# A change to a kernel

A Trainium2 kernel in raw Bass. Each change is traced through the code before it is run; then its result is given, and at the end why.

## The inputs

From the reference program:

~~~python
D_MODEL = 2048
BATCH = 1
SEQ = 1024
DEPTH = 1
RET_HEADS = 4
RET_DK = 128
RET_DV = 256
RET_WIDTH = RET_HEADS * RET_DV
HG_HEADS = 8
HG_DK = 128
HG_DV = 128
HG_WIDTH = HG_HEADS * HG_DV
MIX_WIDTH = RET_WIDTH + HG_WIDTH
RET_CHUNK = 128
HG_CHUNK = 64
ROPE_BASE = 10000.0
EPS = 1e-6
ALPHA = (2.0 * DEPTH) ** 0.25
BETA = (8.0 * DEPTH) ** -0.25
RET_LOG2_DECAY = tuple(5.0 + 7.0 * h / (RET_HEADS - 1) for h in range(RET_HEADS))
SPLITS = (RET_HEADS * RET_DK, RET_HEADS * RET_DK, RET_WIDTH, RET_WIDTH,
          HG_HEADS * HG_DK, HG_HEADS * HG_DK, HG_WIDTH, HG_WIDTH)
IN_WIDTH = sum(SPLITS)
SPLIT_POINTS = [int(v) for v in np.cumsum(SPLITS)[:-1]]
kernel_name = "hymba_retnet_hgrn2_deepnorm_adaln"
_drawn_inputs = setup_inputs
def setup_inputs(seed: int = 0) -> dict:
    key = jax.random.key(seed)
    ks = jax.random.split(key, 12)
    f32 = jnp.float32
    x = jax.random.normal(ks[0], (BATCH, SEQ, D_MODEL), f32)
    c = jax.random.normal(ks[1], (BATCH, D_MODEL), f32)
    offset = jax.random.randint(ks[2], (BATCH, 1), 0, 1024, dtype=jnp.int32)
    positions = (offset + jnp.arange(SEQ, dtype=jnp.int32)[None, :]).astype(jnp.int32)
    w_ada = 0.5 * D_MODEL ** -0.5 * jax.random.normal(ks[3], (DEPTH, D_MODEL, 3 * D_MODEL), f32)
    b_ada = 0.01 * jax.random.normal(ks[4], (DEPTH, 3 * D_MODEL), f32)
    col_scale = jnp.asarray(np.concatenate([
        np.full(n, BETA if j in (2, 6) else 1.0, np.float32) for j, n in enumerate(SPLITS)]))
    w_in = D_MODEL ** -0.5 * jax.random.normal(ks[5], (DEPTH, D_MODEL, IN_WIDTH), f32) * col_scale
    lb_logits = 0.1 * jax.random.normal(ks[6], (DEPTH + 1, HG_HEADS * HG_DK), f32)
    hg_norm_w = 1.0 + 0.02 * jax.random.normal(ks[7], (DEPTH, HG_WIDTH), f32)
    w_out = BETA * MIX_WIDTH ** -0.5 * jax.random.normal(ks[8], (DEPTH, MIX_WIDTH, D_MODEL), f32)
    ln_w = 1.0 + 0.02 * jax.random.normal(ks[9], (DEPTH, D_MODEL), f32)
    ln_b = 0.02 * jax.random.normal(ks[10], (DEPTH, D_MODEL), f32)
    return {"x": x, "c": c, "positions": positions, "w_ada": w_ada, "b_ada": b_ada,
            "w_in": w_in, "lb_logits": lb_logits, "hg_norm_w": hg_norm_w, "w_out": w_out,
            "ln_w": ln_w, "ln_b": ln_b}
def setup_inputs(seed=0):
    import zlib
    import numpy as np
    out = dict(_drawn_inputs(seed))
    spreads = {}
    factors = {'b_ada': 8.0, 'lb_logits': 8.0, 'hg_norm_w': 8.0, 'ln_w': 2.787, 'ln_b': 2.86}
    for name, (base, spread) in spreads.items():
        noise = np.random.default_rng([zlib.crc32(name.encode()), seed]).standard_normal(out[name].shape)
        drawn = base * np.exp(spread * noise) if base else spread * noise
        out[name] = __import__('jax').numpy.asarray(drawn.astype(out[name].dtype))
    for name, factor in factors.items():
        out[name] = (out[name] * factor).astype(out[name].dtype)
    return out
~~~

## The kernel

This version passes the check below. Parts that the changes do not touch are left out, as marked.

~~~python
from contextlib import ExitStack
import numpy as np
import concourse.bass as bass
from concourse import mybir
ACT = mybir.ActivationFunctionType
ALU = mybir.AluOpType
F32 = mybir.dt.float32
F32R = mybir.dt.float32r
U8 = mybir.dt.uint8
I32 = mybir.dt.int32
ds = bass.ds
P = 128
T, D = 1024, 2048
NT, NK = T // P, D // P
# ... lines 15 to 22 left out
STEPS = 8
RING = 4
RET_PANELS = 3 * RET_HEADS
PANELS = RET_PANELS + 4 * PAIRS
BSTEPS = 16
XBUFS = 4
# ... lines 29 to 35 stand in the diff
A_NORM, A_MIX = {17: 0, 18: 1}, {25: 0, 26: 1}
B_NORM, B_MIX = {8: 0, 14: 1}, {11: 0, 14: 1}
def constants():
    i = np.arange(P)
    gamma = 1.0 - 2.0 ** -(5.0 + 7.0 * np.arange(RET_HEADS) / (RET_HEADS - 1))
    scale = float(P) ** -0.5
    diff = (i[None, :] - i[:, None]).astype(np.float64)
    decay = [np.where(diff >= 0, g ** np.maximum(diff, 0), 0.0) * scale for g in gamma]
    q_decay = [np.broadcast_to(g ** (i + 1.0) * scale, (P, P)) for g in gamma]
# ... lines 45 to 52 left out
def hymba_layer(nc, x, c, positions, w_ada, b_ada, w_in, lb_logits, hg_norm_w, w_out, ln_w, ln_b, out):
# ... lines 54 to 56 left out
    mix_hi_dram = nc.dram_tensor("mixed_hi", (NK, P, T), F32, kind="Internal").ap()
    mix_lo_dram = nc.dram_tensor("mixed_lo", (NK, P, T), F32, kind="Internal").ap()
# ... lines 59 to 79 left out
    ones, at = place("ones", at, [P, P])
    smalls_t, at = place("smalls_t", at, [P, 40])
    vecs, at = place("vecs", at, [P, 96])
    stats, at = place("stats", at, [P, 64])
# ... lines 84 to 99 left out
    tmp_s, at = place("tmp_s", at, [P, 512])
# ... lines 101 to 108 left out
    r_t, at = place("r_t", at, [P, T])
# ... lines 110 to 112 left out
    r_o, at = place("r_o", at, [P, 2, T])
# ... lines 114 to 124 left out
    g_q, at = place("g_q", A0, [P, T])
# ... lines 126 to 137 left out
    lnw_bc, lnb_bc = late[:, 0:4, 0:512], late[:, 4:8, 0:512]
    main = nc.alloc_psum_tensor("main", [P, 4, 512], F32)
    sc0 = nc.alloc_psum_tensor("sc0", [P, 512], F32)
    sc1 = nc.alloc_psum_tensor("sc1", [P, 512], F32)
    ops = nc.alloc_psum_tensor("ops", [P, 512], F32)
    aux = nc.alloc_psum_tensor("aux", [P, 512], F32)
    ctx = ExitStack()
    def sem(name):
        return ctx.enter_context(nc.semaphore(name))
# ... lines 147 to 174 left out
    rope_ready, qx_ready = sem("rope_ready"), sem("qx_ready")
    head_ready = sem("head_ready")
    logf_ready = sem("logf_ready")
    b_ready = sem("b_ready")
# ... lines 179 to 184 stand in the diff
        sem("gate_ready"), sem("silu_done"), sem("mixed_ready"), sem("mhi_ready"), sem("mlo_ready"))
    mix_stored = sem("mix_stored")
    mix_in = [sem(f"mix_in{i}") for i in range(NK - 2)]
# ... lines 188 to 195 stand in the diff
        return panel * STEPS + (k + 1), k % RING, panel * 2 + (k // RING + 1)
    def out_step(blk, k):
        return blk * BSTEPS + (PANELS * STEPS + k + 1), k % RING, blk * 4 + (PANELS * 2 + k // RING + 1)
    def ret_chunk(r, c):
# ... lines 200 to 206 left out
    def ret_norm(r, half):
        return r * 2 + half
# ... lines 209 to 214 left out
    def quarters(row):
        return row.rearrange("p (a n) -> p a n", a=4)
# ... lines 217 to 224 left out
    def _(sp):
# ... lines 226 to 228 left out
        sp.dma_start(pos_i[:], positions.to_broadcast([P, T])).then_inc(pos_in, 16)
# ... lines 230 to 256 left out
        def load_split(col, col2, kp):
            dst = w_raw[:, kp % RING, :].rearrange("p (k n) -> p k n", k=2)
            sp.dma_start(dst[:, :, 0:P], w_in_k[:, 2 * kp:2 * kp + 2, ds(col, P)]).then_inc(w_loaded[kp % RING], 16)
            sp.dma_start(dst[:, :, P:2 * P], w_in_k[:, 2 * kp:2 * kp + 2, ds(col2, P)]).then_inc(w_loaded[kp % RING], 16)
        def load_wide(col, kp):
            dst = w_raw[:, kp % RING, :].rearrange("p (k n) -> p k n", k=2)
            sp.dma_start(dst, w_in_k[:, 2 * kp:2 * kp + 2, ds(col, 2 * P)]).then_inc(w_loaded[kp % RING], 32)
# ... lines 264 to 271 left out
        for kp in range(RING):
# ... lines 273 to 297 left out
        def out_slot_free(blk, k):
            if k >= RING:
                sp.wait_ge(w_used, blk * (BSTEPS - 1) + (PANELS * (STEPS - 1) + k - RING + 1))
            elif k == RING - 1:
                sp.wait_ge(bank_done[3], blk + PANELS)
            else:
                sp.wait_ge(w_used, blk * (BSTEPS - 1) + (PANELS * (STEPS - 1) + k - RING + 2))
        def load_out(blk, nb, k):
            sp.dma_start(w_raw[:, k % RING, :], w_out_k[:, k, ds(nb * 512, 512)]).then_inc(w_loaded[k % RING], 32)
# ... lines 307 to 309 left out
        last = PANELS - 1
# ... lines 311 to 322 left out
        def out_loads(blk, nb, first_k=0):
# ... lines 324 to 331 left out
        sp.wait_ge(out_stored, 16 * NT)
        sp.wait_ge(gate_stored, 16)
    @block.tensor
    def _(pe):
        def mm(*a, **k):
            return nc.tensor.matmul(*a, skip_group_check=True, **k)
        pe.wait_ge(tables_in, 48)
        pe.wait_ge(smalls_in, 64)
        nc.tensor.transpose(sc0[:, 0:P], smalls[:], ident[:]).then_inc(smalls_turned, 1)
        for t in range(NT):
            pe.wait_ge(x_normed, t + 1)
            for b in range(4):
                if t >= 1:
                    pe.wait_ge(x_placed, 4 * (t - 1) + b + 1)
                for j in range(4):
                    k = 4 * b + j
                    last = nc.tensor.transpose(main[:, b, j * P:(j + 1) * P], x_in[t % XBUFS][:, k * P:(k + 1) * P], ident[:])
                last.then_inc(x_turned, 1)
        def mod_sums(j):
# ... lines 351 to 355 left out
            for i in range(4):
                for part in range(2):
                    last = mm((sc0, sc1)[j % 2][:, i:i + 1], ada_sum[j % 2][part][:, i * P:(i + 1) * P], ones[:, 0:1],
                              start=(i == 0 and part == 0), stop=(part == 1))
            last.then_inc(mod_done, 1)
# ... lines 361 to 363 left out
        def panel(pj, turned, hooks, first=False):
            for kp in range(STEPS):
# ... lines 366 to 371 left out
                for b in range(4):
# ... lines 373 to 375 left out
                    elif kp == 0:
                        pe.wait_ge(bank_read[b], pj)
                    for kk in range(2):
                        k = 2 * kp + kk
                        if turned:
                            cc, half = b // 2, b % 2
                            for i, (wp, hp) in enumerate(parts):
                                last = mm(main[:, b, :], w_part[wp][:, slot, kk * 256 + cc * P:kk * 256 + (cc + 1) * P],
                                          h_part[hp][:, k, half * 512:(half + 1) * 512],
                                          start=(k == 0 and i == 0), stop=(k == NK - 1 and i == 2))
                        else:
                            for ti in range(2):
                                t = 2 * b + ti
                                for i, (hp, wp) in enumerate(parts):
                                    last = mm(main[:, b, ti * 256:(ti + 1) * 256], h_part[hp][:, k, t * P:(t + 1) * P],
                                              w_part[wp][:, slot, kk * 256:(kk + 1) * 256],
                                              start=(k == 0 and i == 0 and ti == 0), stop=(k == NK - 1 and i == 2))
                    if kp == STEPS - 1:
                        last.then_inc(bank_done[b], 1)
                    elif b == 3:
                        last.then_inc(w_used, 1)
                    for hook in hooks(kp, b):
                        hook()
        def ret_score(r, c):
# ... lines 400 to 406 left out
            mm(sc0[:, 0:P], r_k[:, cs], r_q[:, cs], start=True, stop=True).then_inc(scores_done, 1)
        def ret_kt(r, c):
            cs = slice(c * P, (c + 1) * P)
            if c < 7:
                if not (isinstance(r, int) and r == 0 and c == 0):
                    pe.wait_ge(state_ready, ret_upd(r, c))
                if c == 0 and not isinstance(r, int):
                    pe.wait_ge(ssum_read, ret_norm(r, 0))
                nc.tensor.transpose(aux[:, 0:P], r_k[:, cs], ident[:]).then_inc(kt_done, 1)
        def ret_apply(r, c):
# ... lines 417 to 425 left out
            for e in range(2):
                es = slice(e * P, (e + 1) * P)
                last = mm(ops[:, es], r_v[:, c, es], at_buf[:, c % 2, :], start=True, stop=(c == 0))
                if c:
                    last = mm(ops[:, es], state[:, es], r_qx[:, c * P:(c + 1) * P], start=False, stop=True)
            last.then_inc(pv_done, 1)
            if c < 7:
                pe.wait_ge(kt_copied, ret_upd(r, c + 1))
                mm(aux[:, P:P + RET_DV], kt_buf[:, c % 2, :], r_v[:, c, :], start=True, stop=True).then_inc(kv_done, 1)
        def ret_ssum(r, half):
            pe.wait_ge(sq_ready, ret_norm(r, half + 1))
            if half == 0:
# ... lines 438 to 446 stand in the diff
                pe.wait_ge(lev_ready, n * 4 + (u + 1))
            pe.wait_ge(at_ready, hg_chunk(n, c))
# ... lines 449 to 455 stand in the diff
            u, cc = c // 2, c % 2
            if c < 7:
                pe.wait_ge(state_ready, hg_upd(n, c))
                if c == 0 or (c == 4 and side):
                    pe.wait_ge(ssum_read, hg_norm(n, c // 4))
                nc.tensor.transpose(aux[:, 0:P], lev[:, u % 2, NL, cc * P:(cc + 1) * P], ident[:]).then_inc(kt_done, 1)
        def hg_apply(n, side, c):
# ... lines 463 to 466 left out
            last = mm(ops[:, 0:P], v, at_buf[:, c % 2, :], start=True, stop=(c == 0))
            if c:
                pe.wait_ge(state_ready, hg_upd(n, c))
                last = mm(ops[:, 0:P], state[:, 0:P], qe[:, u % 2, cc * P:(cc + 1) * P], start=False, stop=True)
            last.then_inc(pv_done, 1)
            if c < 7:
                pe.wait_ge(kt_copied, hg_upd(n, c + 1))
                mm(aux[:, P:2 * P], kt_buf[:, c % 2, :], v, start=True, stop=True).then_inc(kv_done, 1)
        def hg_ssum(n, half, upd):
            pe.wait_ge(sq_ready, hg_norm(n, half + 1))
            pe.wait_ge(state_ready, upd)
            pe.wait_ge(ssum_read, hg_norm(n, half))
            mm(aux[:, :], ones[:], tmp_s[:], start=True, stop=True).then_inc(ssum_done, 1)
# ... lines 480 to 526 left out
        def gate_sums(kp, b):
            if kp == STEPS - 1 and b == 3:
                def work():
                    pe.wait_ge(gate_used, 2 * NK)
                    for j, bank in enumerate((sc0, sc1, ops, aux)):
                        last = mm(bank[:, :], ones[:], gate_sum[:, j * 512:(j + 1) * 512], start=True, stop=True)
                    last.then_inc(gate_turned, 1)
# ... lines 534 to 551 left out
        def out_block(blk, half, hooks):
            for k in range(BSTEPS):
# ... lines 554 to 562 left out
                for b in range(4):
                    if k == 0:
                        pe.wait_ge(bank_read[b], blk + PANELS)
                    t = half * 4 + b
                    for i, (hp, wp) in enumerate(parts):
                        last = mm(main[:, b, :], h_part[hp][:, k, t * P:(t + 1) * P], w_part[wp][:, slot, :],
                                  start=(k == 0 and i == 0), stop=(k == BSTEPS - 1 and i == 2))
                    if k == BSTEPS - 1:
                        last.then_inc(bank_done[b], 1)
# ... lines 572 to 582 left out
    def _(act):
        fn = nc.scalar.activation
# ... lines 585 to 630 left out
        for j in range(NK // 2):
# ... lines 632 to 634 left out
            for k in (2 * j, 2 * j + 1):
                if k >= 2:
                    act.wait_ge(h_ready, k - 1)
                fn(h_tmp[:, k % 2, :], lnx_t[:, k, :], ACT.Identity, bias=shift_t[:, k:k + 1],
                   scale=scale1_t[:, k:k + 1])
# ... lines 640 to 643 left out
        def read_banks(pj, dsts, banks):
            for b, dst in zip(banks, dsts):
                act.wait_ge(bank_done[b], pj + 1)
                fn(dst, main[:, b, :], ACT.Copy).then_inc(bank_read[b], 1)
# ... lines 648 to 676 left out
        def hg_chunk_work(n, side, c_score, c_apply, o_free=None):
# ... lines 678 to 704 left out
        def ret_after(r, kp):
            if kp in (1, 2):
                rstd_guard(r, kp - 1)
            if kp in (3, 4, 5, 6):
                i = kp - 3
                half, e = i // 2, i % 2
                hs = slice(half * 512, (half + 1) * 512)
                gate_sigmoid(ret_mix(r, half, e), ret_norm(r, 2), r_g[:, e, hs])
                mixed_hi(ret_mix(r, half, e), ret_norm(r, 2), r_o[:, e, hs])
        def rstd_guard(r, half):
# ... lines 715 to 722 left out
            fn(tmp_e[:], tmp_e[:], ACT.Exp, scale=-0.5).then_inc(rstd_ready, 1)
        def ret_head(r, first):
# ... lines 725 to 734 left out
            for kp in range(STEPS):
# ... lines 736 to 738 left out
                if first and kp == 7:
                    act.wait_ge(gate_turned, 1)
                    for j, bank in enumerate((sc0, sc1, ops, aux)):
                        last = fn(gate_out[0:1, j * 512:(j + 1) * 512], bank[0:1, :], ACT.Copy)
                    last.then_inc(gate_copied, 1)
# ... lines 744 to 753 left out
        def hg_read_qf(n, pj, first=False):
# ... lines 755 to 760 left out
            for b in (2, 3):
                hs = slice((b - 2) * 512, (b - 1) * 512)
                act.wait_ge(bank_done[b], pj + 1)
                fn(g_b[:, hs], main[:, b, :], ACT.Exp, scale=-1.0)
                fn(g_k[:, hs], main[:, b, :], ACT.Exp).then_inc(bank_read[b], 1)
            act.drain()
            fn(g_b[:], g_b[:], ACT.Ln, bias=one_t)
            fn(g_k[:], g_k[:], ACT.Ln, bias=one_t)
        def hg_log(n):
            act.drain()
# ... lines 771 to 773 left out
            act.drain()
            fn(g_b[:], g_b[:], ACT.Ln, scale=head_vecs[:, 1:2], bias=head_vecs[:, 2:3]).then_inc(logf_ready, 1)
        def hg_exps(n, u):
# ... lines 777 to 783 left out
            fn(lev[:, buf, :, :], lev[:, buf, :, :], ACT.Exp).then_inc(lev_exps, 1)
        def hg_chunks(n, side, w, score, apply, o_free):
            c_s, c_a = score.get(w), apply.get(w)
            if c_s is not None or c_a is not None:
                hg_chunk_work(n, side, c_s, c_a, o_free)
        def hg_window(n, w, gen, norm):
            if w == 1:
                hg_log(n)
            if w in norm:
                rstd_hg(n, norm[w])
            for u, at_ in gen.items():
                if at_ == w:
                    hg_exps(n, u)
        def rstd_hg(n, half):
            rstd(hg_norm(n, half), P)
        def hg_mix_work(n, side, half, norm, tail=False):
            hs = slice(half * 512, (half + 1) * 512)
            mix = hg_mix(n, half)
            gate_sigmoid(mix, norm, g_g[:, side, hs])
            if tail:
                act.wait_ge(mixed_ready, mix + 1)
                act.wait_ge(bank_done[3], PANELS)
                fn(h_hi[:, NK - 2 + side, hs], g_o[:, side, hs], ACT.Copy).then_inc(mhi_ready, 1)
# ... lines 807 to 815 left out
        def hg_read_g(pj):
            read_banks(pj, (g_g[:, 1, 0:512], g_g[:, 1, 512:T]), (2, 3))
        def pair(p, first):
            base = 4 * p + RET_PANELS
            for kp in range(STEPS):
# ... lines 821 to 828 left out
                else:
                    hg_chunks(2 * p - 1, 1, 8 + kp, B_SCORE, B_APPLY, 0)
                lead(base, kp)
                if first:
                    ret_after(RET_HEADS - 1, kp)
                else:
                    tail_window(2 * p - 2, 2 * p - 1, 8 + kp, False)
            o_free = p * 128 + 32 * 16
            for kp in range(STEPS):
                if kp == 0:
                    hg_read_qf(2 * p, base, first)
                lead(base + 1, kp)
                hg_window(2 * p, kp, A_GEN, {})
            for kp in range(STEPS):
                if kp == 0:
                    read_banks(base + 1, (g_v[:, 4:6, :], g_v[:, 6:8, :]), (2, 3))
                hg_chunks(2 * p, 0, 8 + kp, A_SCORE, A_APPLY, o_free)
                lead(base + 2, kp)
                hg_window(2 * p, 8 + kp, A_GEN, {})
            for kp in range(STEPS):
                if kp == 0:
                    hg_read_qf(2 * p + 1, base + 2)
# ... lines 851 to 858 stand in the diff
            pair(p, False)
        def out_lead(blk, k, last=False):
            k2 = k + LEAD
            if k2 < BSTEPS:
                w_hi(out_step(blk, k2))
            elif not last:
                w_hi(out_step(blk + 1, k2 - BSTEPS))
        hg_read_g(PANELS - 1)
        for k in range(BSTEPS):
            if k % 2:
                hg_chunks(HG_HEADS - 1, 1, 8 + k // 2, B_SCORE, B_APPLY, 0)
            out_lead(0, k)
            if k % 2:
                tail_window(HG_HEADS - 2, HG_HEADS - 1, 8 + k // 2, True)
# ... lines 873 to 895 stand in the diff
        dve.wait_ge(smalls_placed, 1)
        l0, l1 = smalls_t[:, 0:8], smalls_t[:, 8:16]
        tt(lower, l0, l1, ALU.max)
        dve.drain()
        tt(lbtmp[:, 0:8], l0, lower, ALU.subtract)
        tt(lbtmp[:, 8:16], l1, lower, ALU.subtract)
        dve.drain()
        nc.vector.memset(half_pi, float(np.pi / 2)).then_inc(lb_diff, 1)
        dve.wait_ge(cond_exp, 1)
        ts(cond, cond, 1.0, None, ALU.add)
        dve.drain()
        nc.vector.reciprocal(cond, cond)
        dve.drain()
        tt(cond, cond, smalls_t[:, 24:40], ALU.mult).then_inc(cond_ready, 1)
        dve.wait_ge(lb_exp, 1)
        tt(lower, lbtmp[:, 0:8], lbtmp[:, 8:16], ALU.add)
        dve.drain()
        nc.vector.reciprocal(upper, lower)
        dve.drain()
        tt(lower, lbtmp[:, 0:8], upper, ALU.mult)
        dve.drain()
        ts(upper, lower, -1.0, 1.0, ALU.mult, ALU.add)
        dve.drain()
        ts(ln_upper, upper, 2.0 ** -60, None, ALU.max)
        ts(lower, lower, 2.0 ** -60, None, ALU.max).then_inc(lb_ready, 1)
        dve.wait_ge(cond_ready, 1)
        def ada_add(i):
# ... lines 923 to 925 left out
            for k in range(4):
                w, c_k = ada_in[i % 4][:, k, :], cond[:, 4 * (i % 4) + k:4 * (i % 4) + k + 1]
                acc = ada_sum[(i // 4) % 2][k % 2][:]
                if i % 4 == 0 and k < 2:
                    ts(acc, w, c_k, None, ALU.mult).then_inc(ada_used, 1)
                else:
                    dve.wait_ge(ada_used, 4 * i + k - 1)
                    stt(out=acc, in0=w, scalar=c_k, in1=acc, op0=ALU.mult, op1=ALU.add).then_inc(ada_used, 1)
        for t in range(NT):
            dve.drain()
# ... lines 936 to 938 left out
            dve.drain()
            nc.vector.bn_aggr(stats[:, 2 * t:2 * t + 2], stats[:, 32:56]).then_inc(x_stats, 1)
            if t >= XBUFS:
                ada_add(t - XBUFS)
        def w_lo(step):
            count, slot, _ = step
            dve.wait_ge(w_hi_ready, count)
            tt(w_low[:, slot, :], w_raw[:, slot, :], w_high[:, slot, :].bitcast(F32), ALU.subtract).then_inc(w_lo_ready, 1)
# ... lines 947 to 950 left out
        def mod_columns(j):
# ... lines 952 to 955 left out
            stt(out=scale1_t[:, js], in0=sums[:, 2:4], scalar=1.0, in1=ada_bias[:, 16 + 2 * j:18 + 2 * j],
                op0=ALU.add, op1=ALU.add).then_inc(mod_ready, 1)
# ... lines 958 to 968 left out
        for k in (NK - 2, NK - 1):
            dve.wait_ge(h_made, k + 1)
            tt(h_lo[:, k, :], h_tmp[:, k % 2, :], h_hi[:, k, :].bitcast(F32), ALU.subtract).then_inc(h_last, 1)
        w_lo(start_step(STEPS + 1))
        w_lo(start_step(STEPS + 2))
        def gate_add(i):
            k, hs = i // 2, slice((i % 2) * T, (i % 2 + 1) * T)
# ... lines 976 to 980 left out
            stt(out=gate_sum[:, hs], in0=gate_in[i % 4][:], scalar=cond[:, k:k + 1], in1=gate_sum[:, hs],
                op0=ALU.mult, op1=ALU.add).then_inc(gate_used, 1)
# ... lines 983 to 985 left out
        def read_banks(pj, dsts, banks):
            for b, dst in zip(banks, dsts):
                dve.wait_ge(bank_done[b], pj + 1)
                nc.vector.tensor_copy(dst, main[:, b, :]).then_inc(bank_read[b], 1)
        def rope(x_, pj, banks):
            for b in banks:
                dve.wait_ge(bank_read[b], pj + 1)
            tt(r_t[0:64, :], x_[64:P, :], sin_t[64:P, :], ALU.mult)
            tt(r_t[64:P, :], x_[0:64, :], sin_t[0:64, :], ALU.mult)
            dve.drain()
            tt(x_[:], x_[:], cos_t[:], ALU.mult)
            dve.drain()
        def ret_rope(r, pj):
            dve.wait_ge(trig_ready, 1)
            ts(head_vecs[:, 0:1], k_decay[:, ds(r, 1)], 1.0, None, ALU.mult)
            if not isinstance(r, int):
                dve.wait_ge(ssum_done, ret_norm(r, 0))
            rope(r_q, pj, (0, 1))
            tt(r_q[:], r_q[:], r_t[:], ALU.add)
            dve.drain()
            rope(r_k, pj, (2, 3))
            tt(r_k[:], r_k[:], r_t[:], ALU.add).then_inc(rope_ready, 1)
        def ret_select(r, c):
# ... lines 1009 to 1013 left out
            tt(at_buf[:, c % 2, :], sc0[:, 0:P], decay_m[:, ds(r, 1), :].rearrange("p a n -> p (a n)"),
               ALU.mult).then_inc(at_ready, 1)
        def ret_update(r, c):
            dve.wait_ge(kv_done, ret_upd(r, c + 1))
            if c == 0:
                nc.vector.tensor_copy(state[:], aux[:, P:P + RET_DV]).then_inc(state_ready, 1)
            else:
                dve.wait_ge(state_ready, ret_upd(r, c))
                stt(out=state[:], in0=state[:], scalar=chunk_decay[:, ds(r, 1)], in1=aux[:, P:P + RET_DV],
                    op0=ALU.mult, op1=ALU.add).then_inc(state_ready, 1)
        def silu_mul(mix, gates, o, weight):
            dve.wait_ge(gate_ready, mix + 1)
            tt(gates, gates, tmp_e[:], ALU.mult).then_inc(silu_done, 1)
            dve.wait_ge(silu_done, mix + 1)
            if weight is None:
                tt(o, o, gates, ALU.mult).then_inc(mixed_ready, 1)
            else:
                stt(out=o, in0=o, scalar=weight, in1=gates, op0=ALU.mult, op1=ALU.mult).then_inc(mixed_ready, 1)
        def mixed_lo_in_place(mix, side, hs):
            dve.wait_ge(mhi_ready, mix + 1)
            tt(h_lo[:, NK - 2 + side, hs], g_o[:, side, hs], h_hi[:, NK - 2 + side, hs].bitcast(F32),
               ALU.subtract).then_inc(mlo_ready, 1)
        def mixed_lo(mix, o):
            dve.wait_ge(mhi_ready, mix + 1)
            tt(o, o, tmp_hi[:].bitcast(F32), ALU.subtract).then_inc(mlo_ready, 1)
        def ret_after(r, kp):
            if kp in (1, 2):
                half = kp - 1
                hs = slice(half * 512, (half + 1) * 512)
                dve.wait_ge(rstd_ready, ret_norm(r, half + 1))
                tt(r_o[:, 0, hs], r_o[:, 0, hs], tmp_e[:], ALU.mult)
                tt(r_o[:, 1, hs], r_o[:, 1, hs], tmp_e[:], ALU.mult).then_inc(o_normed, 1)
            if kp in (3, 4, 5, 6):
                half, e = (kp - 3) // 2, (kp - 3) % 2
                hs = slice(half * 512, (half + 1) * 512)
                if kp == 3:
                    dve.drain()
                    dve.wait_ge(o_normed, ret_norm(r, 2))
# ... lines 1052 to 1058 left out
        def ret_head(r, first):
# ... lines 1060 to 1076 left out
            for kp in range(STEPS):
                if kp == 0:
# ... lines 1079 to 1082 left out
                    read_banks(3 * r + 1, (r_v[:, 0:2, :], r_v[:, 2:4, :]), (0, 1))
# ... lines 1084 to 1092 left out
        def hg_read_q(n, pj, first=False):
            if first:
                dve.wait_ge(mix_stored, 32 * 16)
                dve.wait_ge(pv_done, 8 * RET_HEADS)
                dve.wait_ge(ln_ready, 1)
# ... lines 1098 to 1105 stand in the diff
            ts(head_vecs[:, 3:4], ln_upper[:, ds(n, 1)], 1.0, None, ALU.mult).then_inc(head_ready, 1)
        def hg_cumsum(n):
            dve.wait_ge(logf_ready, n + 1)
            for c in range(8):
                cs = slice(c * P, (c + 1) * P)
                last = nc.vector.tensor_tensor_scan(g_b[:, cs], ones[:], g_b[:, cs], 0.0, ALU.mult, ALU.add)
            last.then_inc(b_ready, 1)
        def hg_args(n, u, first=False):
# ... lines 1114 to 1119 left out
            for i, m in enumerate(LEVELS):
# ... lines 1121 to 1123 left out
                tt(lv[:, :, 0, :], mid, bv[:, :, 0, :], ALU.subtract)
                tt(lv[:, :, 1, :], bv[:, :, 1, :], mid, ALU.subtract)
            bv = b.rearrange("p (c m) -> p c m", m=P)
            tt(lev[:, buf, NL, :].rearrange("p (c m) -> p c m", m=P), bv[:, :, P - 1:P].to_broadcast([P, 2, P]), bv,
               ALU.subtract).then_inc(lev_args, 1)
        def hg_select(n, c):
# ... lines 1130 to 1133 left out
            dve.drain()
            nc.vector.tensor_copy(a[0:64, 64:P], sc0[0:64, 64:P])
            for i in range(1, NL):
                dve.drain()
                bank, col = (sc0, i * P) if i < 4 else (sc1, (i - 4) * P)
                last = nc.vector.copy_predicated(a, masks[:, (i - 1) * P:i * P], bank[:, col:col + P])
            last.then_inc(at_ready, 1)
        def hg_update(n, c):
            dve.wait_ge(kv_done, hg_upd(n, c + 1))
            if c == 0:
                nc.vector.tensor_copy(state[:, 0:P], aux[:, P:2 * P]).then_inc(state_ready, 1)
            else:
                dve.wait_ge(state_ready, hg_upd(n, c))
                stt(out=state[:, 0:P], in0=state[:, 0:P], scalar=dec_t[:, (c // 2) % 2, c % 2:c % 2 + 1],
                    in1=aux[:, P:2 * P], op0=ALU.mult, op1=ALU.add).then_inc(state_ready, 1)
        def hg_scale_o(n, side, half):
            hs = slice(half * 512, (half + 1) * 512)
            dve.wait_ge(rstd_ready, hg_norm(n, half + 1))
            tt(g_o[:, side, hs], g_o[:, side, hs], tmp_e[:], ALU.mult).then_inc(o_normed, 1)
        def hg_chunks(n, w, score, apply):
            if w in apply and apply[w] < 7:
                hg_update(n, apply[w])
            if w in score:
                hg_select(n, score[w])
        def hg_window(n, side, w, gen, norm, first=False):
            if w == 1:
                hg_cumsum(n)
            if w in norm:
                hg_scale_o(n, side, norm[w])
            for u, at_ in gen.items():
                if at_ == w:
                    hg_args(n, u, first)
        def hg_mix_work(n, side, half, tail):
            hs = slice(half * 512, (half + 1) * 512)
# ... lines 1168 to 1174 left out
        def tail_window(n_a, n_b, w, tail=False):
            hg_window(n_b, 1, w, B_GEN, B_NORM)
# ... lines 1177 to 1180 left out
        def hg_read_g(pj, n):
            if not isinstance(n, int) or n:
                dve.wait_ge(mixed_ready, hg_mix(n, 0))
            read_banks(pj, (g_g[:, 0, 0:512], g_g[:, 0, 512:T]), (0, 1))
        def pair(p, first):
            base = 4 * p + RET_PANELS
            for kp in range(STEPS):
# ... lines 1188 to 1192 left out
                if not first:
                    hg_chunks(2 * p - 1, 8 + kp, B_SCORE, B_APPLY)
                lead(base, kp)
                if first:
                    ret_after(RET_HEADS - 1, kp)
                else:
                    tail_window(2 * p - 2, 2 * p - 1, 8 + kp)
            for kp in range(STEPS):
                if kp == 0:
                    hg_read_q(2 * p, base, first)
                lead(base + 1, kp)
                hg_window(2 * p, 0, kp, A_GEN, {}, first)
            for kp in range(STEPS):
                if kp == 0:
                    read_banks(base + 1, (g_v[:, 0:2, :], g_v[:, 2:4, :]), (0, 1))
                hg_chunks(2 * p, 8 + kp, A_SCORE, A_APPLY)
                lead(base + 2, kp)
                hg_window(2 * p, 0, 8 + kp, A_GEN, {})
            for kp in range(STEPS):
                if kp == 0:
                    hg_read_q(2 * p + 1, base + 2)
# ... lines 1214 to 1221 stand in the diff
        def out_lead(blk, k, last=False):
            k2 = k + LEAD
            if k2 < BSTEPS:
# ... lines 1225 to 1230 stand in the diff
                tt(z[:, b, ds(nb * 512, 512)], main[:, b, :], gate_bc[:, ds(nb * 512, 512)],
                   ALU.mult).then_inc(bank_read[b], 1)
            for b in range(4):
                dve.wait_ge(bank_read[b], blk + (PANELS + 1))
# ... lines 1235 to 1253 stand in the diff
                hg_chunks(HG_HEADS - 1, 8 + k // 2, B_SCORE, B_APPLY)
            out_lead(0, k)
            if k % 2:
                tail_window(HG_HEADS - 2, HG_HEADS - 1, 8 + k // 2, True)
        dve.wait_ge(gatebc_in, 16)
        make_z(0, 0)
        with dve.Fori(1, 4) as nb:
            for k in range(BSTEPS):
                out_lead(nb, k)
# ... lines 1263 to 1270 stand in the diff
                z_finish(k // 2 - 2, 0)
        dve.wait_ge(out_stored, 64)
        make_z(4, 0)
        with dve.Fori(1, 3) as nb:
            for k in range(BSTEPS):
                out_lead(nb + 4, k)
            make_z(nb + 4, nb)
# ... lines 1278 to 1285 stand in the diff
        tt = nc.gpsimd.tensor_tensor
        nc.gpsimd.memset(smalls[:], 0.0)
        nc.gpsimd.memset(ones[:], 1.0)
        nc.gpsimd.memset(eps_t, EPS)
        pool.drain()
        nc.gpsimd.memset(stats[:, 60:61], 0.0).then_inc(set_up, 1)
# ... lines 1292 to 1295 left out
        pool.drain()
        gts(angle[:], turns[:], freq_t, None, ALU.mult)
        pool.drain()
        big = 12582912.0
        gts(turns[:], angle[:], float(1.0 / (2.0 * np.pi)), big, ALU.mult, ALU.add)
        pool.drain()
        gts(turns[:], turns[:], big, None, ALU.subtract)
        rest = 2.0 * np.pi
        for unit in (2.0 ** -5, 2.0 ** -13, 2.0 ** -21, None):
            part = float(np.floor(rest / unit) * unit) if unit else float(np.float32(rest))
            rest -= part
            pool.drain()
            gts(part_t[:], turns[:], part, None, ALU.mult)
            pool.drain()
            tt(angle[:], angle[:], part_t[:], ALU.subtract)
        pool.drain()
        gts(angle[:], angle[:], 3.1415925, -3.1415925, ALU.min, ALU.max).then_inc(angle_ready, 1)
        for k in range(NK - 2):
            pool.wait_ge(h_made, k + 1)
            tt(h_lo[:, k, :], h_tmp[:, k % 2, :], h_hi[:, k, :].bitcast(F32), ALU.subtract).then_inc(h_ready, 1)
# ... lines 1316 to 1327 left out
        def ret_qx(r):
# ... lines 1329 to 1331 left out
            for c in range(8):
                cs = slice(c * P, (c + 1) * P)
                last = tt(r_qx[:, cs], r_q[:, cs], q_decay_m[:, ds(r, 1), :].rearrange("p a n -> p (a n)"), ALU.mult)
            last.then_inc(qx_ready, 1)
        def store(mix, tile, half, o, done):
            pool.wait_ge(mlo_ready, mix + 1)
            hs = slice(half * 512, (half + 1) * 512)
            dst_hi = mix_hi_dram[ds(tile, 1), :, hs].rearrange("a p n -> p (a n)")
            dst_lo = mix_lo_dram[ds(tile, 1), :, hs].rearrange("a p n -> p (a n)")
            pool.dma_start(dst_hi, tmp_hi[:].bitcast(F32)).then_inc(done, 16)
            pool.dma_start(dst_lo, o).then_inc(done, 16)
        def ret_after(r):
            for half in range(2):
                pool.wait_ge(o_copied, ret_chunk(r, 8))
                if half:
                    pool.wait_ge(ssum_done, ret_norm(r, half))
                else:
# ... lines 1349 to 1355 stand in the diff
        ret_qx(0)
        with pool.Fori(1, RET_HEADS) as r:
            ret_after(r - 1)
            ret_qx(r)
        ret_after(RET_HEADS - 1)
        def hg_levels(n, u):
# ... lines 1362 to 1364 left out
            q, k = g_q[:, us], g_k[:, us]
            for i, m in enumerate(LEVELS):
# ... lines 1367 to 1369 left out
                tt(lv[:, :, 0, :], lv[:, :, 0, :], kv[:, :, 0, :], ALU.mult)
                tt(lv[:, :, 1, :], lv[:, :, 1, :], qv[:, :, 1, :], ALU.mult)
            tt(qe[:, buf, :], qe[:, buf, :], q, ALU.mult)
            tt(lev[:, buf, NL, :], lev[:, buf, NL, :], k, ALU.mult).then_inc(lev_ready, 1)
        def hg_squares(n, side, half, free):
            pool.wait_ge(o_copied, hg_chunk(n, 4 * half + 4))
            pool.wait_ge(ssum_done, hg_norm(n, half))
            pool.wait_ge(mix_stored, free)
            hs = slice(half * 512, (half + 1) * 512)
            tt(tmp_s[:], g_o[:, side, hs], g_o[:, side, hs], ALU.mult).then_inc(sq_ready, 1)
# ... lines 1380 to 1411 left out
        for kp in range(STEPS):
# ... lines 1413 to 1417 left out
        def x_pieces(blk, nb, half):
            for b in range(4):
                if not (isinstance(blk, int) and blk == 0):
                    pool.wait_ge(z_made, blk * 4 + (b - 3))
                src = x_t[:, half * 4 + b, ds(nb * 512, 512)]
# ... lines 1423 to 1431 stand in the diff
            x_pieces(nb, nb, 0)
        pool.wait_ge(bank_done[3], PANELS + 4)
        pool.dma_start(lnw_bc, ln_w.to_broadcast([P, D]).rearrange("p (a n) -> p a n", a=4)).then_inc(lnwb_in, 16)
        pool.dma_start(lnb_bc, ln_b.to_broadcast([P, D]).rearrange("p (a n) -> p a n", a=4)).then_inc(lnwb_in, 16)
        pool.wait_ge(lnwb_in, 32)
        finish(0)
        with pool.Fori(0, 4) as nb:
            x_pieces(nb + 4, nb, 1)
# ... lines 1440 to 1442 left out
_OUTS = [((1, T, D), 'float32')]
# ... lines 1444 to 1459 left out
~~~

## The check

Each version is built for the chip and then run in the instruction-level simulator with its race detector on. The run must end, and the outputs must be finite and agree with the reference within bounds. A version can fail by a data race, a semaphore race, a deadlock, NaN or inf, wrong values, a read of memory that it has not written, or a refusal by the build. The simulator fills memory that was never written with NaN and refuses most reads of bytes that still belong to an earlier tile. The race detector takes semaphore waits and drains, with what follows from them, as order. Queue order serves between TensorE's matmuls and transposes, except in the row-tile case below; on another engine it does not order a compute instruction's write after an earlier compute instruction's read, whatever the distance. It also counts as data races, when nothing orders them, two engines on one PSUM bank and 32-partition quadrant, reads included; two matmuls from different row tiles of one tiling mode into one bank and quadrant; and two Pool instructions in which different Q7 cores both read or both write the same 16 partitions, the cores being counted from each operand's start partition. A wait on an engine's compute instruction covers its earlier compute instructions. Most reads of SBUF or PSUM bytes last written under another tensor's name are refused, padding included.

## Change 1, to the kernel above

~~~diff
--- before.py
+++ after.py
@@ -29,7 +29,7 @@
 LEAD = 3
 A_GEN = {0: 2, 1: 3, 2: 10, 3: 12}
 B_GEN = {0: 2, 1: 3, 2: 6, 3: 8}
-A_SCORE = {8 + c: c for c in range(8)}
+A_SCORE = {8: 0, 9: 1, 10: 2, 11: 3, 13: 4, 14: 5, 15: 6, 16: 7}
 B_SCORE = {4: 0, 5: 1, 6: 2, 7: 3, 9: 4, 10: 5, 11: 6, 12: 7}
 A_APPLY = {s + 1: c for s, c in A_SCORE.items()}
 B_APPLY = {s + 1: c for s, c in B_SCORE.items()}
@@ -179,6 +179,7 @@
     lev_args, lev_exps, lev_ready = sem("lev_args"), sem("lev_exps"), sem("lev_ready")
     scores_done, at_ready, pv_done, o_copied = sem("scores_done"), sem("at_ready"), sem("pv_done"), sem("o_copied")
     kt_done, kt_copied, kv_done, state_ready = sem("kt_done"), sem("kt_copied"), sem("kv_done"), sem("state_ready")
+    sq_parts = sem("sq_parts")
     sq_ready, ssum_done, ssum_read, rstd_ready, o_normed = (
         sem("sq_ready"), sem("ssum_done"), sem("ssum_read"), sem("rstd_ready"), sem("o_normed"))
     gate_ready, silu_done, mixed_ready, mhi_ready, mlo_ready = (
@@ -188,8 +189,9 @@
     gatebc_in, lnwb_in = sem("gatebc_in"), sem("lnwb_in")
     xre_in = [sem(f"xre_in{i}") for i in range(4)]
     z_made = sem("z_made")
-    z_scaled, z_normed, z_done, out_stored = sem("z_scaled"), sem("z_normed"), sem("z_done"), sem("out_stored")
-    zrstd_ready, zvar_ready = sem("zrstd_ready"), sem("zvar_ready")
+    z_scaled, z_normed, z_shifted, out_stored = sem("z_scaled"), sem("z_normed"), sem("z_shifted"), sem("out_stored")
+    z_summed = sem("z_summed")
+    zvar_ready = sem("zvar_ready")
     block = ctx.enter_context(nc.Block())
     LAST_MIX = 4 * RET_HEADS + 2 * (HG_HEADS - 2)
     def in_step(panel, k):
@@ -438,9 +440,7 @@
                 pe.wait_ge(state_ready, ret_upd(r, 7))
             else:
                 pe.wait_ge(ssum_read, ret_norm(r, half))
-            for e in range(2):
-                last = mm(aux[:, :], ones[:], r_t[:, e * 512:(e + 1) * 512], start=(e == 0), stop=(e == 1))
-            last.then_inc(ssum_done, 1)
+            mm(aux[:, :], ones[:], r_t[:, 0:512], start=True, stop=True).then_inc(ssum_done, 1)
         def hg_score(n, side, c):
             u, cc = c // 2, c % 2
             if cc == 0:
@@ -449,7 +449,10 @@
             for i in range(NL):
                 g = lev[:, u % 2, i, cc * P:(cc + 1) * P]
                 bank, col = (sc0, i * P) if i < 4 else (sc1, (i - 4) * P)
-                mm(bank[:, col:col + P], g, g, start=True, stop=True)
+                if i == 0:
+                    mm(sc0[0:64, 64:P], g[:, 0:64], g[:, 64:P], start=True, stop=True)
+                else:
+                    mm(bank[:, col:col + P], g, g, start=True, stop=True)
             cs = slice(c * P, (c + 1) * P)
             mm(sc1[:, 3 * P:4 * P], g_k[:, cs], g_q[:, cs], start=True, stop=True).then_inc(scores_done, 1)
         def hg_kt(n, side, c):
@@ -851,8 +854,8 @@
                 hg_chunks(2 * p, 0, 16 + kp, A_SCORE, A_APPLY, o_free)
                 hg_chunks(2 * p + 1, 1, kp, B_SCORE, B_APPLY, o_free)
                 lead(base + 3, kp)
+                hg_window(2 * p + 1, kp, B_GEN, {})
                 hg_window(2 * p, 16 + kp, {}, A_NORM)
-                hg_window(2 * p + 1, kp, B_GEN, {})
         pair(0, True)
         with act.Fori(1, PAIRS) as p:
             nc.scalar.preload_act_table_set("natural_log_exp_and_others")
@@ -873,23 +876,29 @@
         with act.Fori(1, 4) as nb:
             for k in range(BSTEPS):
                 out_lead(nb, k)
-        def z_rstd(i):
+        def z_norm(i):
             act.wait_ge(zvar_ready, i + 1)
-            v = stats[:, 32 + 2 * (i % 4) + 1:32 + 2 * (i % 4) + 2]
+            m, v = stats[:, 32 + 2 * (i % 4):33 + 2 * (i % 4)], stats[:, 33 + 2 * (i % 4):34 + 2 * (i % 4)]
             fn(v, v, ACT.Ln, bias=eps_t)
             act.drain()
-            fn(v, v, ACT.Exp, scale=-0.5).then_inc(zrstd_ready, 1)
+            fn(v, v, ACT.Exp, scale=-0.5)
+            act.drain()
+            fn(m, m, ACT.Copy, scale=v)
+            act.drain()
+            fn(m, m, ACT.Copy, scale=-1.0)
+            act.drain()
+            fn(z[:, i % 4, :], z[:, i % 4, :], ACT.Identity, bias=m, scale=v).then_inc(z_normed, 1)
         for k in range(BSTEPS):
             out_lead(4, k)
-            if k < 4:
-                z_rstd(k)
+            if 1 <= k <= 4:
+                z_norm(k - 1)
         with act.Fori(5, 7) as blk:
             for k in range(BSTEPS):
                 out_lead(blk, k)
         for k in range(BSTEPS):
             out_lead(7, k, True)
         for i in range(4, 8):
-            z_rstd(i)
+            z_norm(i)
     @block.vector
     def _(dve):
         tt, ts, stt = nc.vector.tensor_tensor, nc.vector.tensor_scalar, nc.vector.scalar_tensor_tensor
@@ -1098,8 +1107,8 @@
             else:
                 dve.wait_ge(lev_ready, n * 4)
                 dve.wait_ge(scores_done, hg_chunk(n, 0))
+            read_banks(pj, (g_q[:, 0:512], g_q[:, 512:T]), (0, 1))
             hg_head(n)
-            read_banks(pj, (g_q[:, 0:512], g_q[:, 512:T]), (0, 1))
         def hg_head(n):
             ts(head_vecs[:, 1:2], upper[:, ds(n, 1)], 1.0, None, ALU.mult)
             ts(head_vecs[:, 2:3], lower[:, ds(n, 1)], 1.0, None, ALU.mult)
@@ -1214,8 +1223,8 @@
                 hg_chunks(2 * p, 16 + kp, A_SCORE, A_APPLY)
                 hg_chunks(2 * p + 1, kp, B_SCORE, B_APPLY)
                 lead(base + 3, kp)
+                hg_window(2 * p + 1, 1, kp, B_GEN, {})
                 hg_window(2 * p, 0, 16 + kp, {}, A_NORM)
-                hg_window(2 * p + 1, 1, kp, B_GEN, {})
         pair(0, True)
         with dve.Fori(1, PAIRS) as p:
             pair(p, False)
@@ -1225,6 +1234,7 @@
                 w_lo(out_step(blk, k2))
             elif not last:
                 w_lo(out_step(blk + 1, k2 - BSTEPS))
+        zst = tmp_s[:, 0:96]
         def make_z(blk, nb):
             for b in range(4):
                 dve.wait_ge(bank_done[b], blk + (PANELS + 1))
@@ -1235,19 +1245,17 @@
                 dve.wait_ge(xre_in[b], blk * 16 + 16)
                 zs = z[:, b, ds(nb * 512, 512)]
                 stt(out=zs, in0=x_re[:, b, :], scalar=ALPHA, in1=zs, op0=ALU.mult, op1=ALU.add).then_inc(z_made, 1)
-        zst = tmp_s[:, 0:96]
+            for b in range(4):
+                dve.wait_ge(z_made, blk * 4 + (b + 1))
+                nc.vector.bn_stats(zst[:, ds(nb * 6 + 24 * b, 6)], z[:, b, ds(nb * 512, 512)])
         def z_moments(i, half):
-            dve.wait_ge(z_made, (half + 1) * 16)
-            for j in range(4):
-                nc.vector.bn_stats(zst[:, 24 * i + 6 * j:24 * i + 6 * j + 6], z[:, i, j * 512:(j + 1) * 512])
-            dve.drain()
             nc.vector.bn_aggr(stats[:, 32 + 2 * i:34 + 2 * i], zst[:, 24 * i:24 * i + 24]).then_inc(zvar_ready, 1)
         def z_finish(i, half):
-            dve.wait_ge(zrstd_ready, half * 4 + i + 1)
-            ts(z[:, i, :], z[:, i, :], stats[:, 32 + 2 * i:33 + 2 * i], stats[:, 33 + 2 * i:34 + 2 * i],
-                        ALU.subtract, ALU.mult)
-            dve.drain()
+            dve.wait_ge(z_normed, half * 4 + i + 1)
             tt(quarters(z[:, i, :]), quarters(z[:, i, :]), lnw_bc, ALU.mult).then_inc(z_scaled, 1)
+            if i % 2:
+                dve.wait_ge(z_scaled, half * 4 + i + 1)
+                tt(quarters(z[:, i, :]), quarters(z[:, i, :]), lnb_bc, ALU.add).then_inc(z_shifted, 1)
         hg_read_g(PANELS - 1, HG_HEADS - 2)
         for k in range(BSTEPS):
             if k % 2:
@@ -1263,8 +1271,10 @@
             make_z(nb, nb)
         for k in range(BSTEPS):
             out_lead(4, k)
-            if k < 4:
-                z_moments(k, 0)
+            if k == 0:
+                dve.drain()
+                for i in range(4):
+                    z_moments(i, 0)
             if k == 4:
                 dve.wait_ge(lnwb_in, 32)
             if k in (4, 6, 8, 10):
@@ -1278,8 +1288,10 @@
         for k in range(BSTEPS):
             out_lead(7, k, True)
         make_z(7, 3)
+        dve.drain()
         for i in range(4):
             z_moments(i, 1)
+        for i in range(4):
             z_finish(i, 1)
     @block.gpsimd
     def _(pool):
@@ -1349,7 +1361,9 @@
                     pool.wait_ge(rope_ready, r + 1)
                 hs = slice(half * 512, (half + 1) * 512)
                 tt(r_t[:, 0:512], r_o[:, 0, hs], r_o[:, 0, hs], ALU.mult)
-                tt(r_t[:, 512:T], r_o[:, 1, hs], r_o[:, 1, hs], ALU.mult).then_inc(sq_ready, 1)
+                tt(r_t[:, 512:T], r_o[:, 1, hs], r_o[:, 1, hs], ALU.mult).then_inc(sq_parts, 1)
+                pool.wait_ge(sq_parts, ret_norm(r, half + 1))
+                tt(r_t[:, 0:512], r_t[:, 0:512], r_t[:, 512:T], ALU.add).then_inc(sq_ready, 1)
             for half in range(2):
                 for e in range(2):
                     store(ret_mix(r, half, e), 2 * r + e, half, r_o[:, e, half * 512:(half + 1) * 512], mix_stored)
@@ -1423,9 +1437,12 @@
                 pool.dma_start(x_re[:, b, :], src).then_inc(xre_in[b], 16)
         def finish(half):
             for i in range(4):
-                pool.wait_ge(z_scaled, half * 4 + i + 1)
-                tt(quarters(z[:, i, :]), quarters(z[:, i, :]), lnb_bc, ALU.add).then_inc(z_done, 1)
-                pool.wait_ge(z_done, half * 4 + i + 1)
+                if i % 2:
+                    pool.wait_ge(z_shifted, half * 2 + (i // 2 + 1))
+                else:
+                    pool.wait_ge(z_scaled, half * 4 + i + 1)
+                    tt(quarters(z[:, i, :]), quarters(z[:, i, :]), lnb_bc, ALU.add).then_inc(z_summed, 1)
+                    pool.wait_ge(z_summed, half * 2 + (i // 2 + 1))
                 pool.dma_start(out_t[:, half * 4 + i, :], z[:, i, :]).then_inc(out_stored, 16)
         x_pieces(0, 0, 0)
         with pool.Fori(1, 4) as nb:
~~~

### Trace

1. Hunks in order.
   - A_SCORE becomes {8:0, 9:1, 10:2, 11:3, 13:4, 14:5, 15:6, 16:7}; A_APPLY follows as s+1.
   - New semaphores: `sq_parts`, `z_shifted`, `z_summed`. `z_done` and `zrstd_ready` go.
   - `ret_ssum`: two accumulating matmuls over `r_t` become one over `r_t[:, 0:512]` into `aux`.
   - `hg_score`: level 0 becomes a 64x64 matmul into `sc0[0:64, 64:P]`.
   - ACT and DVE pair tails: `hg_window(2p+1)` moves before `hg_window(2p)`.
   - ACT `z_rstd` becomes `z_norm`, writing `stats` and `z`.
   - DVE `hg_read_q`: `read_banks` now precedes `hg_head`.
   - DVE `make_z` gains `bn_stats` into `zst` (`tmp_s`); `z_moments` shrinks and `z_finish` changes.
   - Pool `ret_after` adds the two square halves; Pool `finish` adds `lnb_bc` for even i only.

2. A_SCORE against its consumers. Old windows were 8..15 for chunks 0..7; new ones put chunk 4 at 13 and chunk 7 at 16. A_APPLY is {9:0, 10:1, 11:2, 12:3, 14:4, 15:5, 16:6, 17:7}. A_GEN is {0:2, 1:3, 2:10, 3:12}: u=2 is generated at window 10, u=3 at 12. Level buffer u%2=0 is reused by u=2 after chunk 1 is applied at window 10, and u=3 after chunk 3, now applied at 12. A_NORM (if it means {17:0, 18:1}) sits at window 17, where chunk 7 is applied. Does window 16 exist for A? Yes: `hg_chunks(2 * p, 16 + kp, A_SCORE, A_APPLY)` runs at kp=0 and 1 of the fourth panel. B_SCORE starts at 4, so apply 7 at window 17 (kp=1) precedes B's score. Chunk order remains 0..7, so counts `hg_chunk(n,c)` hold.
   In window 12, DVE handles apply 3 with `hg_update`, then `hg_args(n, 3)`; Pool's levels for u=2 follow the exps at 10, before the score at 13. That gives more slack.

3. A_NORM {17:0, 18:1}: does half 1 at window 18 follow apply 7 at 17? Pool squares need `o_copied` at `hg_chunk(n, 8)`. In window 17 the ACT copy of chunk 7 comes in `hg_chunks`, then half 0's rstd. PE's `hg_ssum` for half 0 waits on `state_ready` at `upd` and its position is in left-out lines. Half 0's squares need only chunk 3. `hg_kt` at c==4 waits for `ssum_read` only when `side`, which is B. For side 0, ssum comes after the chunks, as the norms are at 17 and 18. In window 17 chunk 7 has no kt. No circular wait appears in printed lines.

4. Window order swap in the fourth panel. B_GEN {0:2, 1:3, 2:6, 3:8}; kp=1 brings hg_log/hg_cumsum for B and rstd for A at half 0; kp=2 brings args(B,0) and half 1. On ACT: `hg_log(2p+1)` at kp=1 first, then rstd half 0. `hg_log` waits on `head_ready` possibly, from DVE's kp=0. DVE: cumsum waits `logf_ready` n+1, made by that `hg_log`; then scale waits `rstd_ready`. Neither log nor cumsum depends on rstd half 0, and exps at kp=2 depend on args(B,0), which DVE now issues before its half-1 scaling. Args wait on `lev` free, meaning A's chunks applied: chunk 7 at window 17 is earlier. ACT's exps then rstd half 1; DVE args then scale. Consistent order, no cycle. Does rstd of half 1 need `o_normed` of half 0? DVE does that in kp=1. Fine.
   Pool's order is hidden or unchanged: `hg_levels(B,0)` waits on exps and `hg_squares` half 1 waits on `ssum_done` of half 0. If Pool does squares before levels, ACT's exps do not wait on levels for a first use; either order works.

5. `ret_ssum`. Pool writes both halves, `sq_parts` at count 2r+half+1, waits, then adds with `sq_ready`. Queue semantics: the first tt is covered by the second's increment. `ret_norm(r, half+1)` equals 2r+half+1, right. Write r_t[0:512] over its own input elementwise, same cores. WAR against the matmul: half 1 waits `ssum_done`, next head's rope waits `ssum_done` at... `ret_rope` for r waits `ret_norm(r, 0)`=2r, which is all previous. In Fori, `sq_parts` wait value is an expression in r as others are. The `aux` sum equals the two-part sum. Fine.

6. `hg_score` level 0. The full product sat in `sc0[:, 0:P]`; who reads it? `hg_select` prints `copy(a[0:64, 64:P], sc0[0:64, 64:P])`; its earlier lines are hidden but take the diagonal from `sc1[:, 3P:4P]` presumably. Orientation: g.T g gives [i,j] = sum g[:,i] g[:,j]; rows 0:64 and columns 64:128 come from lhsT=g[:,0:64], rhs=g[:,64:128]. Match. Columns i>=1 of sc0 start at P; `copy_predicated` for i in 1..3 reads col i*P. PSUM start partition 0, M=64, K=128: no row tiling, so one row tile. `start=True` clears bits only in quadrants 0 and 1, and other matmuls are single-shot. Does any other reader take sc0[:, 0:P] wholly? The select for level 0 copies only that block, consistent with causal layout. Unwritten bytes do not get read in printed lines.

7. `hg_read_q` swap. Bank reads first need g_q free (waits above kept: `lev_ready`, `scores_done`). `hg_head` rewrites `head_vecs[:, 1:4]`, used by ACT's `hg_log` and gated by `head_ready`; waits for previous readers stand above in both orders. ACT waits for `head_ready` at kp=1. No change in ordering otherwise; the scalar is read from `upper`, constant.

8. `z` path, DVE `make_z`. `bn_stats(zst[:, ds(nb*6 + 24*b, 6)], ...)`: b=0..3, nb=0..3 covers 24 columns per tile: offsets 24b+6nb, max 72+18+6=96. Wait `z_made >= blk*4+b+1`: blk=0,b=0 →1; blk=7,b=3→32. Each increment is by DVE in order, so right. In Fori `make_z(nb + 4, nb)` runs nb=1..2, and `make_z(7, 3)` closes.
   `zst` is `tmp_s`: earlier users under that name are Pool's `hg_squares` write and PE's `hg_ssum` read. Are all earlier reads done? make_z(0,0) waits `bank_done[b] >= PANELS+1`, signalled by PE in the last k of out block 0, after the final head's ssum (window 15 or earlier hook, tail mixing requires it). DVE itself waited `rstd_ready` for the last half in `hg_scale_o`, which follows `ssum_done`. That closes both the PE read and Pool's write.

9. WAR and RAW on the second half. `zst` is rewritten by make_z(4, 0) after `z_moments(i,0)` read it on the same DVE. Queue order does not count; before make_z(4,0) stands `dve.wait_ge(out_stored, 64)`, which follows Pool stores, after z_scaled, after z_normed, after `zvar_ready` 4. Ordered. RAW: k==0 has `dve.drain()` before the four bn_aggr; the second half has a drain too. `stats[:, 32+2i]` written by bn_aggr half 1 versus ACT reads in half 0: DVE waited `z_normed` in `z_finish`, so ordered. `stats[:, 32:40]` mean and variance pairs are distinct per i.

10. ACT `z_norm`. wait `zvar_ready >= i+1`; ln, drain, exp, drain, `fn(m, m, ACT.Copy, scale=v)`: a Copy with a pointer scale. m*rstd, then times -1, then Identity z*rstd + bias. Value right: (z−mean)·rstd. Is a [P,1] tensor scale legal with Copy? The Trainium skill says scale and bias may be pointer operands, and lists id 128 operand handling for Copy without a restriction on scale. `bias=shift_t` with `scale=scale1_t` under Identity already passes. z write versus DVE's bn_stats and stt writes: zvar follows all through the drain. In-place elementwise on one engine. Pool's `x_pieces` does not write z. `half` index: i=4..7 uses i%4. Table sets: Copy, Identity are filler functions; Ln and Exp share a set.
   Position: ACT at k=1..4 of block 4 does `z_norm(k-1)` after out_lead(4,k); DVE aggr at k=0. DVE's z_finish(0) at k=4 waits z_normed 1, given at ACT k=1. z_finish at k=10 waits 4, given at k=4. ACT's w_hi at k waits on loads and on w_low/PE use, up to LEAD=3 ahead; DVE at k=4 has supplied w_lo through k=7. No cycle.

11. `z_finish` and `finish`. i odd: DVE waits `z_scaled >= half*4+i+1`, adds lnb, `z_shifted`: counts 1,2 then 3,4. Pool waits half*2+(i//2+1): i=1→1, i=3→2, half 1→3,4. Even: `z_summed` same counts 1..4. `out_stored` still 16 per tile. DVE tail block's `lnwb_in` wait precedes the lnb read. Two-half order: final waits `out_stored, 16 * NT`. z_made semaphore waits in Pool's `x_pieces` unchanged. A z[:,0] scaled on DVE then added on Pool: ordered. `make_z(4,0)` writing z follows `out_stored` 64.

12. Weighing. No fault follows from the printed lines. The riskiest accesses are `zst` in `tmp_s`, closed by `bank_done` and `rstd_ready`, and the Copy with a pointer scale, where the Trainium skill allows the operand. Level 0's reduced block matches its only printed reader. The hidden lines of `hg_select` and Pool's panel loops leave some doubt. The forecast is a pass.

Verdict before the run: it passes the check (chance of passing: 73 in 100).

### Result

The version deadlocked.

~~~text
DeadlockException: Deadlock detected!
simulate(): machine quiescent with 17 timeline(s) still parked — deadlock:
  Core 0: PE waits for DVE, DVE waits for PE.
  The program has branches, so an instruction said to be still to come may never run.
  Core 0: PE is stuck at I-4367 (Matmult, kernel.py:339): bank_read0 (Sem154) is 14 and must be >= 15. DVE I-10180 (TensorCopy, kernel.py:998) would add 1, but comes 1 instruction after I-10179, where DVE is stuck; 10 more instructions would add to it.
  Core 0: DVE is stuck at I-10179 (EventSemaphore, just before kernel.py:998): scores_done (Sem166) is 39 and must be >= 40. PE I-4395 (Matmult, kernel.py:339) would add 1, but comes 23 instructions after I-4367, where PE is stuck; 24 more instructions would add to it.
  Core 0: ACT is stuck at I-8015 (EventSemaphore, just before kernel.py:767): scores_done (Sem166) is 39 and must 
~~~

## Trying a fix

PE holds at `pe.wait_ge(bank_read[b], pj)` for panel 15: bank_read0 is 14. Its missing increment is DVE's `read_banks(pj, (g_q...` in `hg_read_q(1, 14)`. Before it, DVE needs scores_done `hg_chunk(1, 0)`, 32 retention chunks plus 8, which is 40, and has 39. The ACT line is cut, but also shows scores_done at 39. The new `A_SCORE` puts head 0's chunk 7 at window 16, inside panel 15, behind the bank wait that holds PE. That score reads `g_q` and `g_k`, so the waits must stay. All eight scores must fall in windows 8 to 15 of the third panel; one chunk per window leaves only `8 + c`. Hence this line goes back; `A_APPLY` follows. `B_SCORE` ends at 12, before its next operand read, and needs no change.

~~~diff
--- before.py
+++ after.py
@@ -30,5 +30,5 @@
 A_GEN = {0: 2, 1: 3, 2: 10, 3: 12}
 B_GEN = {0: 2, 1: 3, 2: 6, 3: 8}
-A_SCORE = {8: 0, 9: 1, 10: 2, 11: 3, 13: 4, 14: 5, 15: 6, 16: 7}
+A_SCORE = {8 + c: c for c in range(8)}
 B_SCORE = {4: 0, 5: 1, 6: 2, 7: 3, 9: 4, 10: 5, 11: 6, 12: 7}
 A_APPLY = {s + 1: c for s, c in A_SCORE.items()}
~~~

Chunk 7's score is again issued in window 15, before panel 15's first bank wait, so scores_done can reach 40 and DVE can free bank 0. Chunk 4 returns to window 12, where the starting kernel had it with the same `A_GEN`. What remains is whatever the deadlock hid: the swapped windows, the smaller level 0 product, and `z_norm` with `bn_stats` kept in `tmp_s`. Their counts and orders close on the printed lines, so a pass is likely. Chance of passing: 86 in 100.

The patched version passed the check.

The run confirms that the reverted `A_SCORE` line cures the deadlock; the patched version was not run on a chip. The other hunks passed together, none tested alone. Given up is the change's new schedule: the empty window 12 and the later windows of chunks 4 to 7.

"must fall in windows 8 to 15" holds for the calls as printed. The cycle bars only windows from 16 on; the lower end comes from the printed calls `hg_chunks(2 * p, 8 + kp, A_SCORE, A_APPLY)`. "Their counts and orders close on the printed lines" claims too much: parts of `hg_select` and of the panel loops of PE and Pool are left out, and only the run covers them.

## Why change 1 failed

An engine stays at a wait until its count is reached, and nothing behind it runs. Work that a wait counts must therefore not be queued behind something that the waiting engine has yet to release. Before the change, the head's last score was queued in the third panel, ahead of the fourth panel's bank waits. A chip executing these waits would hang too (not run).

The trace in hindsight. Step 2 went wrong. It asked "Does window 16 exist for A? Yes", and tested only buffer reuse, the order of the chunks and whether a call serves window 16. Its "That gives more slack" holds for Pool's levels before chunk 4's score, and says nothing of chunk 7. It assumed that nothing ahead of that call in the same panel needs chunk 7's score.

Step 7 then named the deciding wait, "waits above kept: `lev_ready`, `scores_done`", without setting its count against the new schedule. The printed DVE code has `hg_read_q(2 * p + 1, base + 2)` under `if kp == 0`, ahead of `hg_chunks(2 * p, 16 + kp, A_SCORE, A_APPLY)`. PE's own call for that score is in left-out lines, but `panel` runs its hooks after the bank wait, and the message puts the score 23 instructions behind it. Step 4's "Consistent order, no cycle" began at kp=1 and took DVE's kp=0 as reached, without tracing the waits there.

Step 2's "now applied at 12" also misleads: chunk 3 was applied at 12 before the change as well. Step 3's "No circular wait appears in printed lines" looked only at the norm waits; beyond them it is false, because the waits of the cycle are printed. Step 12's "No fault follows from the printed lines" is false for the same reason.

To carry over. When work moves later in one engine's queue, evaluate every wait on any other engine that counts it. Check that the moved work is not queued behind a wait whose increment comes, directly or through further engines, only after one of those waits.
